# A change to a kernel

A Trainium2 kernel in raw Bass. Each change is traced through the code before it is run; then its result is given, and at the end why.

## The inputs

From the reference program:

~~~python
D_MODEL = 1024
BATCH = 1
SEQ = 256
DEPTH = 2
HEAD_DIM = 64
FOX_HEADS = 8
SB_HEADS = 8
DIFF_HEADS = 4
DIFF_VDIM = 2 * HEAD_DIM
FOX_WIDTH = FOX_HEADS * HEAD_DIM
SB_WIDTH = SB_HEADS * HEAD_DIM
DIFF_QK_WIDTH = DIFF_HEADS * 2 * HEAD_DIM
DIFF_V_WIDTH = DIFF_HEADS * DIFF_VDIM
BRANCH_WIDTH = 512
N_BRANCHES = 3
Q_BLOCK = 128
FFN_DIM = 3584
N_EXPERTS = 8
TOP_K = 2
RMS_EPS = 1e-6
ALIBI_MAX_BIAS = 8.0
N_DENSE = (DEPTH + 1) // 2
N_MOE = DEPTH // 2
SPLIT_SIZES = (FOX_WIDTH, FOX_WIDTH, FOX_WIDTH, FOX_HEADS,
               SB_WIDTH, SB_WIDTH, SB_WIDTH,
               DIFF_QK_WIDTH, DIFF_QK_WIDTH, DIFF_V_WIDTH,
               N_BRANCHES * D_MODEL)
IN_DIM = sum(SPLIT_SIZES)
kernel_name = 'hybrid_fox_stickbreak_diffattn_moe_block'
_drawn_inputs = setup_inputs
def setup_inputs(seed: int = 0) -> dict:
    key = jax.random.key(seed)
    ks = jax.random.split(key, 20)
    f32 = jnp.float32
    def nrm(k, shape, s):
        return jax.random.normal(k, shape, f32) * s
    return {
        'x': nrm(ks[0], (BATCH, SEQ, D_MODEL), 1.0),
        'c': nrm(ks[1], (BATCH, D_MODEL), 1.0),
        'w_ada': nrm(ks[2], (DEPTH, 2, D_MODEL, 3 * D_MODEL), D_MODEL ** -0.5),
        'b_ada': nrm(ks[3], (DEPTH, 2, 3 * D_MODEL), 0.01),
        'norm_g': 1.0 + nrm(ks[4], (DEPTH, 4, D_MODEL), 0.02),
        'w_in': nrm(ks[5], (DEPTH, D_MODEL, IN_DIM), D_MODEL ** -0.5),
        'fox_f_bias': 2.0 + nrm(ks[6], (DEPTH, FOX_HEADS), 0.5),
        'diff_lambda': nrm(ks[7], (DEPTH, 4, HEAD_DIM), 0.1),
        'diff_subln_g': 1.0 + nrm(ks[8], (DEPTH, DIFF_VDIM), 0.02),
        'w_branch': nrm(ks[9], (DEPTH, N_BRANCHES, BRANCH_WIDTH, D_MODEL), BRANCH_WIDTH ** -0.5),
        'w_out': nrm(ks[10], (DEPTH, D_MODEL, D_MODEL), D_MODEL ** -0.5),
        'ffn_w_gate': nrm(ks[11], (N_DENSE, D_MODEL, FFN_DIM), D_MODEL ** -0.5),
        'ffn_w_up': nrm(ks[12], (N_DENSE, D_MODEL, FFN_DIM), D_MODEL ** -0.5),
        'ffn_w_down': nrm(ks[13], (N_DENSE, FFN_DIM, D_MODEL), FFN_DIM ** -0.5),
        'moe_router': nrm(ks[14], (N_MOE, D_MODEL, N_EXPERTS), D_MODEL ** -0.5),
        'moe_w_gate': nrm(ks[15], (N_MOE, N_EXPERTS, D_MODEL, FFN_DIM), D_MODEL ** -0.5),
        'moe_w_up': nrm(ks[16], (N_MOE, N_EXPERTS, D_MODEL, FFN_DIM), D_MODEL ** -0.5),
        'moe_w_down': nrm(ks[17], (N_MOE, N_EXPERTS, FFN_DIM, D_MODEL), FFN_DIM ** -0.5),
    }
def setup_inputs(seed=0):
    import zlib
    import numpy as np
    out = dict(_drawn_inputs(seed))
    spreads = {}
    factors = {}
    for name, (base, spread) in spreads.items():
        noise = np.random.default_rng([zlib.crc32(name.encode()), seed]).standard_normal(out[name].shape)
        drawn = base * np.exp(spread * noise) if base else spread * noise
        out[name] = __import__('jax').numpy.asarray(drawn.astype(out[name].dtype))
    for name, factor in factors.items():
        out[name] = (out[name] * factor).astype(out[name].dtype)
    return out
~~~

## The kernel

This version passes the check below. Parts that the changes do not touch are left out, as marked.

~~~python
import math
from contextlib import ExitStack
import concourse.bass as bass
from concourse import mybir
F32 = mybir.dt.float32
F32R = mybir.dt.float32r
I32 = mybir.dt.int32
ACT = mybir.ActivationFunctionType
ALU = mybir.AluOpType
AX = mybir.AxisListType
P = 128
D = 1024
SEQ = 256
TILES = SEQ // P
KC = D // P
HEAD = 64
NE = 8
FFN = 3584
NB = 512
UC = 2
FB = FFN // NB
HALF = D // NB
FOX, SB, DIFF = range(3)
# ... lines 24 to 26 left out
RAW = 6
SPLIT = 4
# ... lines 29 to 39 left out
MAX_OVER = 3
WIDE = 1024
UNIT = UC * WIDE
MOE_RAW = 6
FT = 4
# ... lines 45 to 48 left out
MOE_SIZE = [UNIT // 2 if f == FT - 1 else UNIT for _, f in MOE_ORDER for _ in range(4)]
# ... lines 50 to 60 left out
UNITS = []
for _j, (_kind, _n, _c) in enumerate(JOBS[:-2]):
    _k = 4 if _kind == "br" else KC
    UNITS += [(_j, c, c == 0, c + UC == _k) for c in range(0, _k, UC)]
for _lo in (0, 4):
# ... lines 66 to 81 stand in the diff
        late = HEADS[k][0] == DIFF
        ev += [(at, "scores", k), (at + 1, "exp", k), (at + 3 + late, "probsT", k), (at + 5 + late, "values", k)]
        if late:
            ev.append((at + 2, "combine", k))
        elif HEADS[k][0] == FOX:
            ev.append((at + 2, "norm", k))
# ... lines 88 to 95 stand in the diff
    order = {"evac": 0, "gates": 0, "merge": 0, "values": 2, "probsT": 3, "oT": 4, "pair": 6, "scores": 6}
# ... lines 97 to 104 stand in the diff
ADA_MIX = {0: [(1, 1), (1, 0), (0, 2), (1, 2)], 1: [(3, 1), (3, 0), (2, 2), (3, 2)]}
MIX_PIECES = 4 * KC
# ... lines 107 to 111 left out
def build(nc, x, c, w_ada, b_ada, norm_g, w_in, fox_f_bias, diff_lambda, diff_subln_g, w_branch,
# ... lines 113 to 115 left out
    with ctx:
        def sb(name, shape, dt=F32, into=ctx):
            line = LINE if name in FED_TO_PE else ALIGN
            gap = -(-(-nc.sbuf_base // 32) * 32) % line
            if gap:
                into.enter_context(nc.sbuf_tensor(f"before_{name}", [P, gap // 4], F32))
            return into.enter_context(nc.sbuf_tensor(name, shape, dt))
        def sem(name):
            return ctx.enter_context(nc.semaphore(name))
# ... lines 125 to 127 left out
        hT_hi = sb("hT_hi", [P, KC, SEQ], F32R, into=token_stack)
        hT_lo = sb("hT_lo", [P, KC, SEQ], F32R, into=token_stack)
# ... lines 130 to 139 left out
        ada_sum = sb("ada_sum", [P, 4, D])
        ada_bias = sb("ada_bias", [P, D])
        mod_col = sb("mod_col", [P, 2, KC])
        g_col = sb("g_col", [P, KC, 4])
        diag = sb("diag", [P, TILES, P])
        full = sb("full", [P, 2, UC, SEQ])
# ... lines 146 to 148 left out
        g_post = sb("g_post", [P, D])
        c_col = sb("c_col", [P, KC])
        c_silu = sb("c_silu", [P, KC])
        ident = sb("ident", [P, P])
        ident_r = sb("ident_r", [P, P], F32R)
        ones = sb("ones", [P, P])
# ... lines 155 to 165 left out
        mix = ExitStack()
# ... lines 167 to 172 left out
        probsT = sb("probsT", [P, 2, 3 * P], into=mix)
        soft = sb("soft", [P, 2, 3 * P], into=mix)
        stay = sb("stay", [P, 3 * P], into=mix)
        tail = sb("tail", [P, 3 * P], into=mix)
# ... lines 177 to 202 stand in the diff
        start_stack.close()
        spare_stack = ExitStack()
# ... lines 205 to 233 left out
        own_sel = sb("own_sel", [P, TILES, P], F32R, into=moe_stack)
        expert_f = sb("expert_f", [P, 16], into=moe_stack)
# ... lines 236 to 241 stand in the diff
        out_rows = nc.dram_tensor("out_rows", [(NE + MAX_OVER) * P, D], F32, kind="Internal").ap()
        BLANK = ([(slot_rows, b) for b in range(NE + MAX_OVER + 1)]
                 + [(out_rows, NE - 1 + j) for j in range(MAX_OVER + 1)])
        ps = ctx.enter_context(nc.psum_tensor("ps", [P, 8, NB], F32))
        psT = ps[:, 6]
        psO = ps[:, 7]
        raw_landed = [sem(f"raw_landed{i}") for i in range(RAW)]
        moe_landed = [sem(f"moe_landed{i}") for i in range(MOE_RAW)]
# ... lines 250 to 262 stand in the diff
        hT_filled, hT_half, hT_ready = sem("hT_filled"), sem("hT_half"), sem("hT_ready")
# ... lines 264 to 292 left out
        full_by_act, full_by_dve = sem("full_by_act"), sem("full_by_dve")
# ... lines 294 to 303 left out
        MIX_AT = [0, MIX_UNITS + PASS_UNITS]
# ... lines 305 to 346 left out
        def moe_w(i):
            s = i % SPLIT
            pair = (hi_wide[:, s], lo_wide[:, s]) if s < SPLIT // 2 else (
                w_hi_more[:, s - SPLIT // 2], w_lo_more[:, s - SPLIT // 2])
            return [w[:, 0:MOE_SIZE[i]] for w in pair]
        def moe_steps(f, pas):
            return pas * FT + (FB + f)
# ... lines 354 to 360 stand in the diff
            elif kind == "out":
                w, at = w_out[layer], NB * col
            elif kind == "gl":
                w, at = w_in[layer], W_OFF["gl"] + n * D + NB * col
# ... lines 365 to 371 stand in the diff
        def y_block(s, i, t):
            c = i if s % 2 else 1 - i
# ... lines 374 to 379 stand in the diff
            bank = ([[6, 7, 0, 2], [1, 3, 6, 7]] if s == 1 else [[4, 5, 6, 7], [2, 3, 4, 5]])[t][b]
            return ps[:, bank, 0:SEQ].rearrange("p (c k) -> p c k", k=P)
# ... lines 382 to 406 left out
        def by_tile(hT, c0=0, nc_=KC):
            return hT[:, c0:c0 + nc_, :].rearrange("p c (t k) -> p t c k", t=TILES)
        def ada_rows(s):
            return w_ada[s // 2, s % 2].rearrange("(p k) n -> k p n", k=KC)
# ... lines 411 to 418 left out
        def _(sp):
            def load_unit(u, src):
# ... lines 421 to 423 left out
                sp.dma_start(slot, src).then_inc(raw_landed[s], 16)
            def load_piece(p, s, part, c0):
# ... lines 426 to 428 left out
                row = w[c0] if isinstance(c0, int) else w[bass.ds(c0, 1)].rearrange("o p n -> p (o n)")
                sp.dma_start(ada_piece[:, p[0] % ADA], row[:, part * D:(part + 1) * D]
                             ).then_inc(ada_landed[p[0] % ADA], 16)
            def load_bias(k, s, part):
                sp.wait_ge(bias_used, k)
                sp.dma_start(ada_bias[0:1, :], b_ada[s // 2, s % 2:s % 2 + 1, part * D:(part + 1) * D]
                             ).then_inc(bias_landed, 16)
            def load_g(s):
# ... lines 437 to 452 stand in the diff
                                     ).then_inc(small_landed, 16)
                        sp.dma_start(dl[:], diff_lambda[layer:layer + 1].partition_broadcast(P)
                                     ).then_inc(small_landed, 16)
                        sp.dma_start(subln[:], diff_subln_g[layer:layer + 1, :].partition_broadcast(P)
# ... lines 457 to 463 stand in the diff
                        if p % KC == 0:
                            load_bias(BIAS0[2 * layer] + p // KC, s, part)
# ... lines 466 to 473 stand in the diff
            def ffn(u0, w_gate, w_up, w_down):
                def wide(at, step, w, cols):
                    for k in range(4):
                        load_unit((u0 + at + k, step), chunks(w)[:, UC * k:UC * (k + 1), cols])
                def down(at, step, f):
                    rows = w_down.rearrange("(f r) n -> f r n", r=NB)
                    rows = rows[f] if isinstance(f, int) else rows[bass.ds(f, 1)].rearrange("o r n -> (o r) n")
# ... lines 481 to 518 left out
            def moe(pas, e, begun=0):
                first = isinstance(pas, int) and pas == 0
                for i in range(begun, MOE_UNITS):
# ... lines 522 to 525 left out
                    src = moe_source(i, e)
                    sp.dma_start(moe_raw(i).rearrange("p (c n) -> p c n", n=src.shape[2]), src
                                 ).then_inc(moe_landed[i % MOE_RAW], 16)
                    if i == 12 and not first:
                        sp.wait_ge(out_copied, pas)
                        sp.wait_ge(rows_zeroed, 16 * len(BLANK))
# ... lines 532 to 537 left out
                    if i == 20:
                        if not first:
                            sp.wait_ge(out_stored, pas * 16)
# ... lines 541 to 548 stand in the diff
                    for part, tile in enumerate((ada_bias, g_post)):
                        sp.dma_start(tile[0:1, :], b_ada[0, 0:1, part * D:(part + 1) * D]).then_inc(bias_landed, 16)
# ... lines 551 to 558 left out
            for i in range(MOE_RAW // 2):
                src = moe_source(i, 0)
# ... lines 561 to 579 left out
        def _(pool):
# ... lines 581 to 586 left out
            own(nc.gpsimd.affine_select(out=ident[:], in_=ident[:], compare_op=ALU.not_equal, fill=1.0,
                                        base=0, pattern=[[-1, P]], channel_multiplier=1))
            own(nc.gpsimd.affine_select(out=tri[:], in_=ones[:], compare_op=ALU.is_ge, fill=0.0,
                                        base=0, pattern=[[1, P]], channel_multiplier=-1))
            nc.gpsimd.affine_select(out=tri_strict[:], in_=ones[:], compare_op=ALU.is_gt, fill=0.0,
                                    base=0, pattern=[[1, P]], channel_multiplier=-1).then_inc(consts_ready, 1)
# ... lines 593 to 600 stand in the diff
                own(nc.gpsimd.memset(cum[:], 0.0))
                own(nc.gpsimd.memset(key_rows[:], 1.0))
                own(nc.gpsimd.affine_select(out=key_rows[:], in_=key_rows[:], compare_op=ALU.is_ge, fill=0.0,
                                            base=-16, pattern=[[0, 1]], channel_multiplier=1))
                own(nc.gpsimd.affine_select(out=key_rows[:], in_=key_rows[:], compare_op=ALU.is_ge, fill=0.0,
                                            base=31, pattern=[[0, 1]], channel_multiplier=-1))
# ... lines 607 to 647 left out
        def _(pe):
# ... lines 649 to 715 left out
            def of(hi, lo):
                return lambda t, c: (hi[:, c, t * P:(t + 1) * P], lo[:, c, t * P:(t + 1) * P])
# ... lines 718 to 732 left out
            ada_rows_summed = ada_sum.rearrange("p a n -> p (a n)")
            def column_sum(s, i, tile, part, blocks=range(KC)):
                for k in blocks:
# ... lines 736 to 744 stand in the diff
                    last = mm(ps[:, 0, (KC + k) * 4:(KC + k + 1) * 4], g_pre[:, k * P:(k + 1) * P], ident[:, 0:4],
                              start=True, stop=True)
                last.then_inc(g_turned, 1)
            def on_zeros(bank, n):
                for _ in range(n):
                    mm(ps[:, bank], zero_r[:, 0:P], zero_r[:], start=True, stop=True)
# ... lines 751 to 769 left out
            def mixer(layer):
# ... lines 771 to 911 left out
                def diff_values(k):
                    hd = HEADS[k][1]
                    pe.wait_ge(t_read, uses0 + T_AT[("probsT", k)] + 1)
                    pe.wait_ge(o_ready, heads0 + k)
                    if hd == 0:
                        pe.wait_ge(job_read, job_reads(layer, 3 * DIFF))
                    for b in range(TILES):
                        o = diff_out(k, b)
                        for s in range(b + 1):
# ... lines 921 to 932 stand in the diff
                            event(ev.pop(0))
                        continue
                    if i == MIX_UNITS - 4:
                        pe.wait_ge(mT_ready, 2 * layer + 2)
                        event(ev.pop(0))
# ... lines 938 to 944 stand in the diff
                        if before >= 0:
                            if JOBS[before][0] == "br":
                                pe.wait_ge(merged_ready, merges(layer, before))
                            else:
                                pe.wait_ge(job_read, job_reads(layer, before))
                        if j in (9, 10):
                            pe.wait_ge(scale_ready, 2 * (2 * layer + 1) + j - 8)
                        if kind == "br" and n == DIFF:
                            pe.wait_ge(t_read, uses0 + T_AT[("oT", 1)] + 1)
                        elif kind == "br":
                            pe.wait_ge(o_ready, heads0 + 8 * (n + 1))
                    if kind == "out" and opens:
                        pe.wait_ge(mT_ready, 2 * layer + 1)
# ... lines 958 to 965 stand in the diff
                            event(ev.pop(0))
                    banks = [ps[:, b0], ps[:, b0 + 1]]
                    if kind in "qk":
                        turned_unit((MIX_AT[layer] + i, 0), banks, c0, opens, closes, half_way)
# ... lines 970 to 973 left out
            def ffn(u0):
                tiles = range(TILES)
                gates = [ps[:, 4 + t] for t in tiles]
# ... lines 977 to 1097 left out
            def add_last():
                for t in range(TILES):
# ... lines 1100 to 1104 left out
                    for b in range(HALF):
                        pe.wait_ge(last_lo, b + 1)
                        cols = slice(WIDE + b * NB, WIDE + (b + 1) * NB)
# ... lines 1108 to 1118 left out
            pe.wait_ge(consts_ready, 1)
            pe.wait_ge(rows_blank, 1)
# ... lines 1121 to 1133 stand in the diff
            def turn_raw(t):
                pe.wait_ge(gate_ready, 3)
                pe.wait_ge(x_ready, 5 + t)
                for k in range(KC):
                    last = nc.tensor.transpose(raw_x(t, k // 4)[:, k % 4], xs[:, t, k * P:(k + 1) * P], ident[:])
                    if k % 4 == 3:
                        last.then_inc(hT_filled, 1)
            def logits(t, half):
                pe.wait_ge(hT_ready, raw_left(t, half) + 1)
# ... lines 1143 to 1172 left out
        def _(act):
# ... lines 1174 to 1182 left out
            def split_to(n):
                while done[0] < n:
                    split((done[0], 0))
                    done[0] += 1
# ... lines 1187 to 1205 left out
            def square_rows(s, t):
                if s:
                    act.wait_ge(x_ready, 2 * (s - 1) + t + 1)
                elif t == 0:
                    act.wait_ge(x_landed, 16)
                own(go(mod_junk[:], xs[:, t], ACT.Square, accum_out=stat[:, 10 + t:11 + t]))
                own(go(stat[:, 12 + t:13 + t], stat[:, 10 + t:11 + t], ACT.Ln, bias=eps_col[:, 0:1],
                       scale=1.0 / D))
                go(stat[:, 14 + t:15 + t], stat[:, 12 + t:13 + t], ACT.Exp, scale=-0.5).then_inc(rstd_ready, 1)
# ... lines 1215 to 1260 left out
            def last_close():
                for t in range(TILES):
                    for b in range(HALF):
# ... lines 1264 to 1266 left out
                        act.sem_inc(block_squared, 1)
                        if b == 0:
                            own(go(stat[:, 4 + t:5 + t], stat[:, 2 * t:2 * t + 1], ACT.Identity,
                                   bias=eps_col[:, 0:1], scale=1.0 / D))
                    own(go(stat[:, 6 + t:7 + t], stat[:, 2 * t + 1:2 * t + 2], ACT.Ln, bias=stat[:, 4 + t:5 + t],
                           scale=1.0 / D))
# ... lines 1273 to 1297 stand in the diff
            def mixer(layer):
# ... lines 1299 to 1305 stand in the diff
                        act.wait_ge(small_landed, 64 * (layer + 1))
                        go(wff_split[:, :, 0], wff[:], ACT.Copy).then_inc(wff_half, 1)
                    elif what == "ff":
                        act.wait_ge(t_filled, uses0 + T_AT[e[1:]] + 1)
                        act.wait_ge(gates_blank, layer + 1)
                        go(cumT[0:16, :], psT[0:16, 0:SEQ], ACT.Copy).then_inc(t_read, 1)
                    elif what == "consts":
# ... lines 1313 to 1316 left out
                        go(mask_r[:], maskf.rearrange("p (m k) -> p m k", m=2), ACT.Copy).then_inc(mask_ready, 1)
                    elif what == "logf":
# ... lines 1319 to 1321 left out
                        go(fgate[:, 2], fgate[:, 1], ACT.Ln, bias=one_col[:, 0:1]).then_inc(fsoft_ready, 1)
                    elif what == "lam":
                        act.wait_ge(lam_a, layer + 1)
                        go(lam[:, 2:4], lam[:, 0:2], ACT.Exp).then_inc(lam_b, 1)
                    elif what == "cumT":
                        act.wait_ge(t_filled, uses0 + T_AT[e[1:]] + 1)
                        go(cumT[:], psT[:, 0:SEQ], ACT.Copy).then_inc(t_read, 1)
                    elif what == "evac":
# ... lines 1330 to 1336 stand in the diff
                            go(values_in[:, n % 2], src, ACT.Copy).then_inc(job_read, 1)
                        else:
                            go(qkT[:, n % 2, "qk".index(kind)].rearrange("p (a c) k -> p a (c k)", a=2), src, ACT.Copy,
                               scale=HEAD ** -0.5 if kind == "q" else 1.0).then_inc(job_read, 1)
# ... lines 1341 to 1348 left out
                    elif what == "exp":
                        k = e[2]
                        branch = HEADS[k][0]
                        before = k - 1 if branch == DIFF else k - 2
# ... lines 1353 to 1384 left out
                    elif what == "gates":
                        _, _, n, col = e
# ... lines 1387 to 1390 left out
                        go(staged[:], ps[:, pair(j):pair(j) + 2], ACT.Sigmoid).then_inc(job_read, 1)
                    elif what == "mergedT":
                        half = e[2]
                        act.wait_ge(mT_filled, 2 * layer + half + 1)
                        dst = by_tile(hT_hi, 4 * half, 4)
                        for t in range(TILES):
# ... lines 1397 to 1403 stand in the diff
            def ffn(u0):
                gates, ups = ps[:, 4:6], ps[:, 6:8]
                def silu(f, at, step):
                    act.wait_ge(unit_used, place((u0 + at, step)))
                    if not isinstance(f, int):
                        act.wait_ge(act_done, f)
                    go(gate_s[:], gates, ACT.Silu).then_inc(silu_done, 1)
# ... lines 1411 to 1429 left out
            def moe(pas, last_one=False):
# ... lines 1431 to 1500 left out
                go(xg_hi[:], xg_full, ACT.Copy).then_inc(xg_half, 1)
                splits(46, 48)
            def result(n):
                act.wait_ge(unit_used, n * MOE_UNITS + FFN_AT[1])
                act.wait_ge(out_free, n)
                go(half_rows(e_out), ps[:, 0:2], ACT.Copy).then_inc(out_copied, 1)
            act.wait_ge(c_landed, 16)
            go(c_silu[:], c_col[:], ACT.Silu).then_inc(c_ready, 1)
# ... lines 1509 to 1515 stand in the diff
            ffn(FFN_AT[0])
# ... lines 1517 to 1523 left out
            for t in range(TILES):
                go(h[:, t], xs[:, t], ACT.Copy, scale=stat[:, 14 + t:15 + t]).then_inc(xhat_ready, 1)
# ... lines 1526 to 1550 left out
        def _(dve):
# ... lines 1552 to 1560 left out
            def split_to(n):
                while done[0] < n:
                    split((done[0], 0))
                    done[0] += 1
# ... lines 1565 to 1583 left out
            def scale(s, i):
                dve.wait_ge(mod_summed, 2 * s + i + 1)
                sums = ps[:, sums_bank(s, i), i * KC:(i + 1) * KC]
                if i == 0:
                    stt(mod_col[:, 0], sums, 1.0, g_col[:, :, s], ALU.add, ALU.mult).then_inc(scale_ready, 1)
                else:
                    copy(mod_col[:, 1], sums).then_inc(scale_ready, 1)
# ... lines 1591 to 1664 left out
            def last_close():
                dve.wait_ge(gate_ready, 4)
                def scaled(t, b):
                    cols = slice(b * NB, (b + 1) * NB)
                    own(tt(h[:, t, cols], ps[:, 4 + 2 * t + b], mod_gate[:, cols], ALU.mult))
                for t in range(TILES):
                    for b in range(HALF):
                        dve.wait_ge(block_squared, 2 * t + b + 1)
# ... lines 1673 to 1693 stand in the diff
                heads0, uses0 = NH * layer, NT * layer
                base = MIX_AT[layer]
                def event(e):
# ... lines 1697 to 1701 left out
                    elif what == "ffback":
                        dve.wait_ge(t_filled, uses0 + T_AT[e[1:]] + 1)
                        tt(fgate[:, 0], psT[:, 0:16].rearrange("p (t n) -> p t n", t=TILES),
                           f_bias[:].unsqueeze(1).to_broadcast([P, TILES, 8]), ALU.add).then_inc(fpre_ready, 1)
# ... lines 1706 to 1799 left out
                    elif what == "merge":
# ... lines 1801 to 1807 stand in the diff
                            tt(dst, br, staged[:], ALU.mult).then_inc(merged_ready, 1)
                        else:
                            own(tt(staged[:], br, staged[:], ALU.mult))
                            tt(dst, dst, staged[:], ALU.add).then_inc(merged_ready, 1)
# ... lines 1812 to 1817 left out
                    elif what == "mergedT":
                        half = e[2]
                        dve.wait_ge(mT_half, 2 * layer + half + 1)
                        for t in range(TILES):
                            last = tt(by_tile(hT_lo, 4 * half, 4)[:, t],
                                      ps[:, 4 + 2 * half + t].rearrange("p (c k) -> p c k", k=P),
                                      by_tile(hT_hi, 4 * half, 4)[:, t].bitcast(F32), ALU.subtract)
                        last.then_inc(mT_ready, 1)
                limit = base + MIX_UNITS
# ... lines 1827 to 1833 stand in the diff
                        s, part = ADA_MIX[layer][p // KC]
# ... lines 1835 to 1837 left out
            def ffn(u0):
# ... lines 1839 to 1842 left out
                def product(f, at, step):
                    dve.wait_ge(silu_done, f + 1)
                    dve.wait_ge(unit_used, place((u0 + at, step)))
# ... lines 1846 to 2019 left out
            def rows_of_slots():
# ... lines 2021 to 2032 left out
                copy(row_i[:], row_f[:]).then_inc(row_ready, 1)
            def last_result():
                for b in range(HALF):
                    cols = slice(WIDE + b * NB, WIDE + (b + 1) * NB)
# ... lines 2037 to 2042 left out
            dve.sem_inc(rows_blank, 1)
# ... lines 2044 to 2069 stand in the diff
            done[0] = FFN_AT[0] + PASS_UNITS
            seam(1, MIX_AT[1])
# ... lines 2072 to 2080 left out
            last.then_inc(full_by_dve, 1)
# ... lines 2082 to 2099 left out
def kernel(**inputs):
# ... lines 2101 to 2106 left out
    for name in _INS:
        a = _np.ascontiguousarray(inputs[name])
        arrays[f"in_{name}_dram"] = a
        args.append(nc.dram_tensor(f"in_{name}_dram", a.shape, _mybir.dt.from_np(a.dtype), kind="ExternalInput").ap())
    for i, (shape, dtype) in enumerate(_OUTS):
        dt = _mybir.dt.from_np(_np.dtype(dtype))
        args.append(nc.dram_tensor(f"out_{i}_dram", shape, dt, kind="ExternalOutput").ap())
# ... lines 2114 to 2116 left out
~~~

## The check

Each version is built for the chip and then run in the instruction-level simulator with its race detector on. The run must end, and the outputs must be finite and agree with the reference within bounds. A version can fail by a data race, a semaphore race, a deadlock, NaN or inf, wrong values, a read of memory that it has not written, or a refusal by the build. The simulator fills memory that was never written with NaN and refuses most reads of bytes that still belong to an earlier tile. The race detector takes semaphore waits and drains, with what follows from them, as order. Queue order serves between TensorE's matmuls and transposes, except in the row-tile case below; on another engine it does not order a compute instruction's write after an earlier compute instruction's read, whatever the distance. It also counts as data races, when nothing orders them, two engines on one PSUM bank and 32-partition quadrant, reads included; two matmuls from different row tiles of one tiling mode into one bank and quadrant; and two Pool instructions in which different Q7 cores both read or both write the same 16 partitions, the cores being counted from each operand's start partition. A wait on an engine's compute instruction covers its earlier compute instructions. Most reads of SBUF or PSUM bytes last written under another tensor's name are refused, padding included.

## Change 1, to the kernel above

~~~diff
--- before.py
+++ after.py
@@ -66,16 +66,23 @@
     for _c in range(HALF):
         UNITS += [(len(JOBS) - 2 + _c, c, c == 0, c + UC == KC) for c in (_lo, _lo + UC)]
 assert len(UNITS) == MIX_UNITS
-JOB_END = {u[0]: i for i, u in enumerate(UNITS)}
+FIRST_UNITS = 12
+EARLY = [u for lo in (0, KC // 2) for u in UNITS[:FIRST_UNITS] if lo <= u[1] < lo + KC // 2]
+UNITS = [EARLY + UNITS[FIRST_UNITS:], UNITS]
+JOB_END = [{u[0]: i for i, u in enumerate(units)} for units in UNITS]
 HEADS = [(FOX, h) for h in range(8)] + [(SB, h) for h in range(8)] + [(DIFF, h) for h in range(4)]
 PAIR_AT = [13, 16, 19, 22] + [26, 29, 32, 35]
 SCORE_AT = [at + half for at in PAIR_AT for half in range(2)] + [39, 42, 45, 48]
-def mixer_events():
-    ev = [(0, "wff"), (3, "ff"), (3.5, "ffback"), (4, "logf"), (4, "lam"), (5, "lam2"), (6, "consts"),
-          (7, "cum"), (10, "cumT")]
+def mixer_events(layer):
+    if layer:
+        ev = [(0, "wff"), (3, "ff"), (3.5, "ffback"), (4, "logf"), (4, "lam"), (5, "lam2"), (6, "consts"),
+              (7, "cum"), (10, "cumT")]
+    else:
+        ev = [(5, "wff"), (6.5, "ff"), (7, "ffback"), (8, "logf"), (8, "lam"), (8, "lam2"), (9, "consts"),
+              (9.5, "cum"), (10.5, "cumT")]
     for n in range(3):
-        e = 12 * n
-        ev += [(e + (4 if n == 2 else 3), "evac", 3 * n), (e + 7, "evac", 3 * n + 1), (e + 11, "evac", 3 * n + 2)]
+        for j in range(3 * n, 3 * n + 3):
+            ev.append((JOB_END[layer][j] + (j == 3 * DIFF), "evac", j))
     for pair, at in enumerate(PAIR_AT):
         ev.append((at, "pair", 2 * pair))
     for k, at in enumerate(SCORE_AT):
@@ -88,8 +95,8 @@
     ev += [(55, "diffnorm"), (56, "diffscale"), (60, "oT", 0), (62, "oT", 1)]
     for n in range(3):
         for c in range(HALF):
-            ev.append((JOB_END[9 + 4 * n + 2 * c], "gates", n, c))
-            ev.append((JOB_END[9 + 4 * n + 2 * c + 1], "merge", n, c))
+            ev.append((JOB_END[layer][9 + 4 * n + 2 * c], "gates", n, c))
+            ev.append((JOB_END[layer][9 + 4 * n + 2 * c + 1], "merge", n, c))
     ev += [(69, "mergedT", 0), (73, "mergedT", 1)]
     ev += [(at + part / 2, "mod", i, part) for i, at in enumerate(MOD_AT) for part in range(KC // UC)]
     ev.append((GATE_AT, "gate"))
@@ -97,8 +104,10 @@
     return sorted(ev, key=lambda x: (x[0], 2.5 if x[1:] == ("evac", 6) else order.get(x[1], 1)))
 GATE_AT = MIX_UNITS - 4
 MOD_AT = [32, 36.5]
-EVENTS = mixer_events()
-T_USES = [e[1:] for e in EVENTS if e[1] in ("ff", "ffback", "cum", "cumT", "probsT", "oT")]
+EVENTS = [mixer_events(layer) for layer in range(2)]
+T_USES, T_USES_LATER = [[e[1:] for e in events if e[1] in ("ff", "ffback", "cum", "cumT", "probsT", "oT")]
+                        for events in EVENTS]
+assert T_USES == T_USES_LATER
 T_AT = {key: i for i, key in enumerate(T_USES)}
 NT = len(T_USES)
 NH = len(HEADS)
@@ -177,26 +186,27 @@
         dist_r = sb("dist_r", [P, 3 * P], F32R, into=mix)
         slope_r = sb("slope_r", [P, 4, P], F32R, into=mix)
         mask_r = sb("mask_r", [P, 2, P], F32R, into=mix)
+        cum_mov = sb("cum_mov", [P, 3 * P], F32R, into=mix)
+        wff_split = sb("wff_split", [P, KC, 2, 8], F32R, into=mix)
+        fgate = sb("fgate", [P, 4, TILES, 8], into=mix)
+        cum_split = sb("cum_split", [P, TILES, 16], F32R, into=mix)
+        hstat = sb("hstat", [P, 4, 12], into=mix)
+        dstat = sb("dstat", [P, 2, 8], into=mix)
+        behind_start = sb("behind_start", [P, P, 2], into=mix)
         maskf = sb("maskf", [P, 2 * P], into=mix)
         distf = sb("distf", [P, 3 * P], into=mix)
         zeros = sb("zeros", [P, SEQ], into=mix)
         wff = sb("wff", [P, KC, 8], into=mix)
-        wff_split = sb("wff_split", [P, KC, 2, 8], F32R, into=mix)
         f_bias = sb("f_bias", [P, 8], into=mix)
-        fgate = sb("fgate", [P, 4, TILES, 8], into=mix)
         cum = sb("cum", [P, TILES, P], into=mix)
         cumT = sb("cumT", [P, SEQ], into=mix)
         gate_sum = sb("gate_sum", [P, 8], into=mix)
-        cum_mov = sb("cum_mov", [P, 3 * P], F32R, into=mix)
         cum_sel = sb("cum_sel", [P, 8, P], F32R, into=mix)
-        cum_split = sb("cum_split", [P, TILES, 16], F32R, into=mix)
         own_rows = sb("own_rows", [P, 8], into=mix)
         key_rows = sb("key_rows", [P, 1], into=mix)
         dl = sb("dl", [P, 4, HEAD], into=mix)
         lam = sb("lam", [P, 8], into=mix)
         subln = sb("subln", [P, P], into=mix)
-        hstat = sb("hstat", [P, 4, 12], into=mix)
-        dstat = sb("dstat", [P, 2, 8], into=mix)
         mix.close()
         start_stack = ExitStack()
         ada_start = sb("ada_start", [P, KC, 2, D], into=start_stack)
@@ -236,6 +246,7 @@
         expert_i = sb("expert_i", [P, 16], I32, into=moe_stack)
         moe_stack.close()
         e_out = ada_bias
+        x_kept = h[:, 0].rearrange("p (a n) -> p a n", a=HALF)
         diff_rows = full.rearrange("p t c n -> p t (c n)")
         y_rows = ada_sum.rearrange("p (q t) n -> p q t n", q=2)
         slot_rows = nc.dram_tensor("slot_rows", [(NE + MAX_OVER + 1) * P, D], F32, kind="Internal").ap()
@@ -250,13 +261,14 @@
         hi_ready, lo_ready, unit_used = sem("hi_ready"), sem("lo_ready"), sem("unit_used")
         ada_landed = [sem(f"ada_landed{i}") for i in range(ADA)]
         ada_used, bias_landed, bias_used = sem("ada_used"), sem("bias_landed"), sem("bias_used")
-        start_landed = [sem(f"start_landed{i}") for i in range(KC)]
+        start_landed = [sem(f"start_landed{i}") for i in range(2 * KC)]
         start_used, x_landed, c_landed = sem("start_used"), sem("x_landed"), sem("c_landed")
         small_landed, gpre_landed, gpost_landed = sem("small_landed"), sem("gpre_landed"), sem("gpost_landed")
         router_landed, consts_ready, mixconst_ready = sem("router_landed"), sem("consts_ready"), sem("mixconst_ready")
         mask_ready, c_ready = sem("mask_ready"), sem("c_ready")
         sums_bcast, gate_ready, scale_ready = sem("sums_bcast"), sem("gate_ready"), sem("scale_ready")
         mod_summed = sem("mod_summed")
+        first_summed, first_scaled, x_saved = sem("first_summed"), sem("first_scaled"), sem("x_saved")
         rows_blank, xhat_ready, g_turned = sem("rows_blank"), sem("xhat_ready"), sem("g_turned")
         y_squared, y_scaled, y_done = sem("y_squared"), sem("y_scaled"), sem("y_done")
         rstd_ready, x_ready, diag_ready = sem("rstd_ready"), sem("x_ready"), sem("diag_ready")
@@ -354,7 +366,7 @@
         def chunks(w):
             return w.rearrange("(c p) n -> p c n", p=P)
         def unit_source(layer, i):
-            j, c0, _, _ = UNITS[i]
+            j, c0, _, _ = UNITS[layer][i]
             kind, n, col = JOBS[j]
             if kind == "br":
                 w, at = w_branch[layer, n], NB * col
@@ -365,7 +377,9 @@
             else:
                 w, at = w_in[layer], W_OFF[f"{kind}{n}"]
             return chunks(w)[:, c0:c0 + UC, at:at + NB]
-        def pair(j):
+        def pair(j, layer=1):
+            if layer == 0 and j == 2:
+                return 4
             return (j % 2) * 2 if j < len(JOBS) - 2 else 2 * JOBS[j][2]
         def half_rows(tile, n0=0):
             return tile.rearrange("p (a n) -> p a n", a=HALF)
@@ -374,6 +388,12 @@
             return ps[:, 2 * c + t], slice(c * NB, (c + 1) * NB)
         def sums_bank(s, i):
             return [i, 2 - 2 * i, 6 + i, 2 - 2 * i][s]
+        def first_bank(half, pair_):
+            return 6 * half + pair_
+        def half_cols(half):
+            return slice(half * NB, (half + 1) * NB)
+        def kept_x(k):
+            return x_kept[:, (k - 4) // UC, (k % UC) * SEQ:(k % UC + 1) * SEQ]
         def turned_x(k):
             return ps[:, 4 + k // UC, (k % UC) * SEQ:(k % UC + 1) * SEQ]
         def turned_pair(s, t, b):
@@ -437,16 +457,18 @@
                 if s:
                     sp.wait_ge(gate_ready, s)
                 else:
-                    sp.wait_ge(start_used, 2 * KC)
+                    sp.wait_ge(start_used, 4 * KC)
                 sp.dma_start(g_post[:], rows_of_g(s // 2, 2 * (s % 2) + 1)).then_inc(gpost_landed, 16)
+            def load_start(half, k):
+                rows = ada_rows(0)[k][:, 0:2 * D].rearrange("p (a n) -> p a n", a=2)
+                sp.dma_start(ada_start[:, k, :, half_cols(half)], rows[:, :, half_cols(half)]
+                             ).then_inc(start_landed[half * KC + k], 16)
             def mixer(layer):
                 p = 0
                 for i in range(MIX_UNITS):
                     if i == RAW:
                         if layer:
                             sp.wait_ge(y_squared, 8)
-                        else:
-                            sp.wait_ge(start_used, 2 * KC)
                         sp.dma_start(wff[:], chunks(w_in[layer])[:, :, W_OFF["ff"]:W_OFF["ff"] + 8]
                                      ).then_inc(small_landed, 16)
                         sp.dma_start(f_bias[:], fox_f_bias[layer:layer + 1, :].partition_broadcast(P)
@@ -457,7 +479,7 @@
                                      ).then_inc(small_landed, 16)
                         if layer == 0:
                             sp.dma_start(wr[:], chunks(moe_router[0])).then_inc(router_landed, 16)
-                    if i == RAW + 4:
+                    if i == 2 * RAW + 4:
                         load_g(2 * layer)
                     while p < MIX_PIECES and PIECE_AT[p] + PIECE_LEAD <= i:
                         s, part = ADA_MIX[layer][p // KC]
@@ -466,8 +488,11 @@
                         load_piece((PIECE0[2 * layer] + p, 0), s, part, p % KC)
                         p += 1
                     load_unit((MIX_AT[layer] + i, 0), unit_source(layer, i))
-                    if layer == 0 and i % 5 == 4 and i // 5 < len(BLANK):
-                        rows, b = BLANK[i // 5]
+                    if layer == 0 and 1 <= i < 1 + KC // 2:
+                        for k in (2 * i - 2, 2 * i - 1):
+                            load_start(1, k)
+                    if layer == 0 and i >= 16 and i % 4 == 0:
+                        rows, b = BLANK[i // 4 - 4]
                         sp.dma_start(rows[b * P:(b + 1) * P].rearrange("p (a n) -> p a n", a=HALF),
                                      zero_r[:].bitcast(F32).unsqueeze(1).to_broadcast([P, HALF, NB])
                                      ).then_inc(rows_zeroed, 16)
@@ -541,8 +566,7 @@
                         sp.sem_inc(out_free, 1)
             sp.dma_start(c_col[:], c.rearrange("b (p k) -> p (b k)", p=P)).then_inc(c_landed, 16)
             for k in range(KC):
-                sp.dma_start(ada_start[:, k], ada_rows(0)[k][:, 0:2 * D].rearrange(
-                    "p (a n) -> p a n", a=2)).then_inc(start_landed[k], 16)
+                load_start(0, k)
                 if k == 0:
                     sp.wait_ge(consts_ready, 1)
                     sp.wait_ge(rows_blank, 1)
@@ -593,8 +617,6 @@
             for layer in range(2):
                 if layer:
                     pool.wait_ge(y_squared, 8)
-                else:
-                    pool.wait_ge(start_used, 2 * KC)
                 own(nc.gpsimd.memset(cumT[:], 0.0))
                 nc.gpsimd.tensor_tensor(gate_sum[:], ident[:, 0:8], ident[:, 8:16], ALU.add).then_inc(gates_blank, 1)
                 own(nc.gpsimd.memset(zeros[:], 0.0))
@@ -736,9 +758,15 @@
                     last = mm(ps[:, sums_bank(s, i), i * KC + k:i * KC + k + 1],
                               tile[:, part * D + k * P:part * D + (k + 1) * P], ones[:, 0:1], start=True, stop=True)
                 return last
-            def first_modulation(i):
-                pe.wait_ge(start_used, 2 * KC - 1 + i)
-                column_sum(0, i, ada_rows_summed, 1 - i).then_inc(mod_summed, 1)
+            def first_sums(half):
+                pe.wait_ge(start_used, 2 * KC * (half + 1))
+                for pair_ in range(2):
+                    for i in range(2):
+                        for k in range(4 * half + UC * pair_, 4 * half + UC * pair_ + UC):
+                            last = mm(ps[:, first_bank(half, pair_), i * KC + k:i * KC + k + 1],
+                                      ada_rows_summed[:, (1 - i) * D + k * P:(1 - i) * D + (k + 1) * P], ones[:, 0:1],
+                                      start=True, stop=True)
+                    last.then_inc(mod_summed if half else first_summed, 1)
             def turn_g():
                 pe.wait_ge(gpre_landed, 16)
                 for k in range(KC):
@@ -921,12 +949,12 @@
                             last = mm(o, probsT[:, k % 2, (b + s) * P:(b + s + 1) * P],
                                       values_in[:, DIFF % 2, s, hd * P:(hd + 1) * P], start=s == 0, stop=s == b)
                     last.then_inc(values_done, 1)
-                ev = list(EVENTS)
+                ev, units = list(EVENTS[layer]), UNITS[layer]
                 if layer:
                     banks = [ps[:, pair(0)], ps[:, pair(0) + 1]]
                     first_units(2, [((MIX_AT[1] + i, 0), banks, of(hT_hi, hT_lo), c0)
-                                    for i, (_, c0, _, _) in enumerate(UNITS[:4])])
-                for i, (j, c0, opens, closes) in enumerate(UNITS):
+                                    for i, (_, c0, _, _) in enumerate(units[:4])])
+                for i, (j, c0, opens, closes) in enumerate(units):
                     kind, n, col = JOBS[j]
                     if layer and i < 4:
                         while ev and ev[0][0] == i:
@@ -938,7 +966,7 @@
                         assert not ev
                         last_units(2 * layer, [
                             ((MIX_AT[layer] + i + m, 0), [ps[:, pair(jm) + t] for t in range(TILES)],
-                             of(hT_hi, hT_lo), cm, m % 2 == 1) for m, (jm, cm, _, _) in enumerate(UNITS[-4:])])
+                             of(hT_hi, hT_lo), cm, m % 2 == 1) for m, (jm, cm, _, _) in enumerate(units[-4:])])
                         return
                     if opens:
                         before = j - 2
@@ -958,8 +986,11 @@
                     if kind == "out" and c0 == 4:
                         pe.wait_ge(mT_ready, 2 * layer + 2)
                     sta = of(oT_hi[:, n % 2], oT_lo[:, n % 2]) if kind == "br" else of(hT_hi, hT_lo)
-                    b0 = pair(j)
-                    if j == 0:
+                    b0 = pair(j, layer)
+                    if layer == 0 and i == FIRST_UNITS // 2:
+                        pe.wait_ge(x_saved, 1)
+                        first_sums(1)
+                    if layer == 0 and i < FIRST_UNITS:
                         before_first(c0)
                     def half_way():
                         while ev and ev[0][0] < i:
@@ -1121,13 +1152,12 @@
             on_zeros(1, 14)
             for k in range(KC):
                 pe.wait_ge(start_landed[k], 16)
-                on_zeros(1, 4)
+                on_zeros(1, 2)
                 if k == 2:
                     turn_g()
                 if k == 5:
                     turn_rows()
-            for i in range(2):
-                first_modulation(i)
+            first_sums(0)
             mixer(0)
             ffn(FFN_AT[0])
             mixer(1)
@@ -1273,25 +1303,25 @@
                     go(stat[:, 8 + t:9 + t], stat[:, 6 + t:7 + t], ACT.Exp, scale=-0.5).then_inc(rstd_ready, 1)
             def modulated(out, rows, k):
                 return go(out, rows, ACT.Identity, bias=mod_col[:, 1, k:k + 1], scale=mod_col[:, 0, k:k + 1])
-            def first_norm():
-                for t in range(TILES):
-                    square_rows(0, t)
-                split_to(1)
-                act.wait_ge(scale_ready, 2)
-                for b in range(KC // UC):
+            def first_norm(half):
+                x_of = kept_x if half else turned_x
+                for b in (2 * half, 2 * half + 1):
                     if b % 2 == 0:
-                        act.wait_ge(hT_filled, b + 1)
-                        if b:
-                            act.wait_ge(hT_ready, b - 1)
+                        act.wait_ge(scale_ready if half else first_scaled, 1)
+                        if half:
+                            act.wait_ge(hT_ready, 1)
+                        else:
+                            act.wait_ge(hT_filled, 1)
                         for k in range(UC):
-                            last = modulated(full[:, b % 2, k], turned_x(UC * b + k), UC * b + k)
+                            last = modulated(full[:, 0, k], x_of(UC * b + k), UC * b + k)
                         last.then_inc(full_by_act, 1)
-                        act.wait_ge(full_by_act, b // 2 + 1)
+                        act.wait_ge(full_by_act, half + 1)
                     else:
-                        act.wait_ge(full_by_dve, b // 2 + 1)
+                        act.wait_ge(full_by_dve, half + 1)
                     go(hT_hi[:, UC * b:UC * b + UC], full[:, b % 2], ACT.Copy).then_inc(hT_half, 1)
-                    if b < 2:
-                        split_to(2 + b)
+            def keep_x():
+                act.wait_ge(hT_filled, KC // UC)
+                go(x_kept, ps[:, 6:8], ACT.Copy).then_inc(x_saved, 1)
             def first_block(i):
                 act.wait_ge(moe_landed[i], moe_landings(i, 0))
                 go(moe_w(i)[0], moe_raw(i), ACT.Copy).then_inc(hi_ready, 1)
@@ -1299,7 +1329,7 @@
                 heads0, uses0 = NH * layer, NT * layer
                 base = MIX_AT[layer]
                 def job_wait(j):
-                    act.wait_ge(unit_used, base + JOB_END[j] + 1)
+                    act.wait_ge(unit_used, base + JOB_END[layer][j] + 1)
                 def event(e):
                     what = e[1]
                     if what == "wff":
@@ -1330,7 +1360,7 @@
                         j = e[2]
                         kind, n, _ = JOBS[j]
                         job_wait(j)
-                        src = ps[:, pair(j):pair(j) + 2]
+                        src = ps[:, pair(j, layer):pair(j, layer) + 2]
                         if kind == "v":
                             if n == DIFF:
                                 act.wait_ge(values_done, heads0 + 8)
@@ -1397,7 +1427,7 @@
                             last = go(dst[:, t], ps[:, 4 + 2 * half + t].rearrange("p (c k) -> p c k", k=P), ACT.Copy)
                         last.then_inc(mT_half, 1)
                 limit = base + MIX_UNITS
-                for e in EVENTS:
+                for e in EVENTS[layer]:
                     split_to(min(base + int(e[0]) + 1 + AHEAD, limit))
                     event(e)
                 split_to(limit)
@@ -1509,7 +1539,14 @@
             act.wait_ge(consts_ready, 1)
             go(ident_r[:], ident[:], ACT.Copy)
             use_exp_ln()
-            first_norm()
+            for t in range(TILES):
+                square_rows(0, t)
+            split_to(1)
+            first_norm(0)
+            split_to(2)
+            keep_x()
+            split_to(FIRST_UNITS // 2 + 1)
+            first_norm(1)
             mixer(0)
             use_exp_ln()
             seam(0, FFN_AT[0])
@@ -1673,21 +1710,41 @@
                         scaled(t, b)
                     dve.wait_ge(rstd_ready, 15 + t)
                     stt(xs[:, t], h[:, t], stat[:, 8 + t:9 + t], xs[:, t], ALU.mult, ALU.add).then_inc(x_ready, 1)
-            def first_norm():
-                dve.wait_ge(scale_ready, 2)
-                for b in range(KC // UC):
-                    if b % 2 == 0:
-                        dve.wait_ge(hT_filled, b + 2)
-                        if b:
-                            dve.wait_ge(hT_ready, b)
-                        for k in range(UC):
-                            own(modulated(full[:, 1, k], turned_x(UC * b + UC + k), UC * b + UC + k))
-                        dve.sem_inc(full_by_dve, 1)
+            def start_sums(half, k):
+                cols = half_cols(half)
+                dve.wait_ge(start_landed[half * KC + k], 16)
+                if k == 0:
+                    dve.wait_ge(bias_landed, 32)
+                for i, (part, row) in enumerate(((1, g_post), (0, ada_bias))):
+                    if k:
+                        dve.wait_ge(start_used, 2 * (half * KC + k - 1) + i + 1)
+                    stt(ada_sum[:, part, cols], ada_start[:, k, part, cols], c_silu[:, k:k + 1],
+                        ada_sum[:, part, cols] if k else row[:, cols], ALU.mult, ALU.add).then_inc(start_used, 1)
+            def first_scale(half):
+                for pair_ in range(2):
+                    b = 2 * half + pair_
+                    blocks = slice(UC * b, UC * b + UC)
+                    bank = ps[:, first_bank(half, pair_)]
+                    dve.wait_ge(mod_summed if half else first_summed, pair_ + 1)
+                    own(stt(mod_col[:, 0, blocks], bank[:, blocks], 1.0, g_col[:, blocks, 0], ALU.add, ALU.mult))
+                    copy(mod_col[:, 1, blocks], bank[:, KC + UC * b:KC + UC * b + UC]
+                         ).then_inc(scale_ready if half else first_scaled, 1)
+            def first_norm(half):
+                b = 2 * half + 1
+                if half:
+                    dve.wait_ge(scale_ready, 2)
+                    dve.wait_ge(hT_ready, 2)
+                    dve.wait_ge(x_saved, 1)
+                else:
+                    dve.wait_ge(first_scaled, 2)
+                    dve.wait_ge(hT_filled, 2)
+                for k in range(UC):
+                    own(modulated(full[:, 1, k], (kept_x if half else turned_x)(UC * b + k), UC * b + k))
+                dve.sem_inc(full_by_dve, 1)
+                for b in (2 * half, 2 * half + 1):
                     dve.wait_ge(hT_half, b + 1)
                     tt(hT_lo[:, UC * b:UC * b + UC], full[:, b % 2], hT_hi[:, UC * b:UC * b + UC].bitcast(F32),
                        ALU.subtract).then_inc(hT_ready, 1)
-                    if b < 2:
-                        split_to(2 + b)
             def modulated(out, rows, k):
                 return ts(out, rows, mod_col[:, 0, k:k + 1], mod_col[:, 1, k:k + 1], ALU.mult, ALU.add)
             def mixer(layer):
@@ -1801,7 +1858,7 @@
                         _, _, n, col = e
                         j = 9 + 4 * n + 2 * col + 1
                         dve.wait_ge(job_read, job_reads(layer, j - 1))
-                        dve.wait_ge(unit_used, base + JOB_END[j] + 1)
+                        dve.wait_ge(unit_used, base + JOB_END[layer][j] + 1)
                         br = ps[:, pair(j):pair(j) + 2]
                         dst = h[:, :, col * NB:(col + 1) * NB]
                         if n == 0:
@@ -1827,7 +1884,7 @@
                 p = 0
                 for i in range(MIX_UNITS):
                     split_to(min(base + i + 1 + AHEAD, limit))
-                    for e in EVENTS:
+                    for e in EVENTS[layer]:
                         if int(e[0]) == i:
                             event(e)
                     while p < MIX_PIECES and PIECE_AT[p] <= i:
@@ -2044,26 +2101,26 @@
             dve.wait_ge(c_ready, 1)
             dve.wait_ge(consts_ready, 1)
             for k in range(KC):
-                dve.wait_ge(start_landed[k], 16)
-                if k == 0:
-                    dve.wait_ge(bias_landed, 32)
-                for i, (part, row) in enumerate(((1, g_post), (0, ada_bias))):
-                    if k:
-                        dve.wait_ge(start_used, 2 * (k - 1) + i + 1)
-                    stt(ada_sum[:, part], ada_start[:, k, part], c_silu[:, k:k + 1],
-                        ada_sum[:, part] if k else row[:], ALU.mult, ALU.add).then_inc(start_used, 1)
-                if k == 0:
-                    dve.wait_ge(start_used, 2)
-                    dve.sem_inc(bias_used, 2)
-                if k == 3:
+                start_sums(0, k)
+                if k == 4:
                     for t in range(TILES):
                         diagonal(0, t)
                     dve.wait_ge(g_turned, 1)
                     own(copy(g_col[:], ps[:, 0, 4 * KC:8 * KC].rearrange("p (k a) -> p k a", a=4)))
             split_to(1)
-            for i in range(2):
-                scale(0, i)
-            first_norm()
+            first_scale(0)
+            first_norm(0)
+            split_to(2)
+            for k in range(KC):
+                start_sums(1, k)
+                if k == 0:
+                    dve.wait_ge(start_used, 2 * KC + 2)
+                    dve.sem_inc(bias_used, 2)
+                if k % 2 == 1:
+                    split_to(3 + k // 2)
+            split_to(FIRST_UNITS // 2 + 1)
+            first_scale(1)
+            first_norm(1)
             mixer(0)
             seam(0, FFN_AT[0])
             ffn(FFN_AT[0])
~~~

### Trace

1. The diff, in order.
   - `UNITS` becomes one list per layer. Layer 0 starts with `EARLY`. `JOB_END` and `EVENTS` become per layer.
   - `mixer_events(0)` places the early T uses later, and `evac` is placed from `JOB_END`. `T_USES` is asserted equal across layers.
   - The mix stack is reordered, and `behind_start` (1 KiB per partition) is padding against `ada_start`.
   - `x_kept` is a view of `h[:, 0]`.
   - `start_landed` grows from 8 to 16 semaphores. `first_summed`, `first_scaled` and `x_saved` are new.
   - `pair(j, layer)` gives banks 4 and 5 to job 2 in layer 0. `first_bank` uses 0, 1 and then 6, 7.
   - SP: `load_start` by halves, the `start_used` waits before `wff` removed, `load_g` at unit 16, blank stores at units 16, 20 and so on.
   - Pool: its `start_used` wait is removed.
   - PE: `first_sums`, the per-layer unit list, `first_sums(1)` at unit 6, and `before_first` for 12 units.
   - ACT and DVE: `first_norm` by halves, `keep_x`, `start_sums`, `first_scale`.

2. The new unit order. The first three jobs have `_k` = 8 and UC = 2, so they make 12 units. `EARLY` filters on c < 4, then on c >= 4. Layer 0 units by (job, c0): 0:(0,0), 1:(0,2), 2:(1,0), 3:(1,2), 4:(2,0), 5:(2,2), 6:(0,4), 7:(0,6), 8:(1,4), 9:(1,6), 10:(2,4), 11:(2,6). `opens` travels with the tuple, so it is true at units 0, 2 and 4. Layer 0 `JOB_END` is 7, 9, 11 for jobs 0, 1, 2. In layer 1 it is 3, 7, 11. Job 6 ends at 27, and 27 + 1 = 28 equals the old 24 + 4. These counts agree.

3. T uses. Layer 0 has ff 6.5, ffback 7, cum 9.5, cumT 10.5, and layer 1 has 3, 3.5, 7, 10. The order is the same and `probsT` follows in both, so the assertion holds.

4. Blank stores. `BLANK` has (8+3+1) + 4 = 16 entries. There are 36 q/k/v units, 24 gate units, 12 branch units and 8 output units, so MIX_UNITS = 80. Units 16, 20, ..., 76 give indices 0 to 15. All 16 are issued and none is out of range.

5. First half of the start. `load_start(0, k)` writes columns 0:512 of both parts. `start_sums(0, k)` waits on `start_landed[k]` and adds 2 per k, so `start_used` is 16 after k = 7. PE's `first_sums(0)` waits for 2*8*1 = 16 and writes banks 0 and 1, one increment of `first_summed` each. Does DVE's earlier read of bank 0 for `g_col` meet PE's new write? That copy stands in the k = 4 trip under `own`, before the increments that reach 16. Closed. `first_scale(0)` reads bank 0 at `first_summed` 1 and bank 1 at 2, while PE is on the other bank or beyond.

6. x in banks 4 to 7. ACT reads bank 4 for k 0, 1 and DVE reads bank 5 for k 2, 3. `keep_x` waits `hT_filled` >= 4, copies banks 6 and 7 into `x_kept`, and increments `x_saved`. PE waits for `x_saved` 1 before `first_sums(1)` writes banks 6 and 7. DVE waits for it before reading `kept_x`. These orders close.

7. Second-half loads. SP issues `load_start(1, k)` after units 1 to 4, two at a time: k = 0..7. They write columns 512:1024, disjoint from half 0, so no reuse wait is needed. DVE's `start_sums(1, k)` takes `start_used` to 32. `load_g` at unit 16 waits for 32, which DVE can reach without PE's second sums as long as its intervening splits proceed. The last split before `first_scale(1)` is of unit 6, which with SPLIT = 4 needs the slot of unit 2 free. PE can finish units 0 to 3, so that is met.

8. The reordered SBUF. ACT's writes to names left before `behind_start` that overlap `ada_start`, such as `wff_split`, stand in events after `first_norm(1)`, which follows `start_used` 32 through `mod_summed` and `scale_ready`. The printed Pool writes (`cumT`, `gate_sum`, `zeros`, `cum`, `key_rows`) and SP's `wff` and `f_bias` come after the padding. Whether the padding crosses the 64 KiB of `ada_start` depends on sizes in left-out lines.

9. PE at layer 0, by hand. Units 0 and 1: job 0, banks 0 and 1. Unit 2: job 1 opens, `before` = -1, no wait. Unit 3 follows. Unit 4 is (2, 0) with `opens` true. `before = j - 2` gives 0, so `if before >= 0:` is taken. `JOBS[0]` is a q, k or v job, as `evac` covers jobs 0 to 8, so it is no branch and the line is `pe.wait_ge(job_read, job_reads(layer, before))`, that is job 0 of layer 0.
   Does the bank change spare this wait? `pair(2, 0)` returns 4, but the wait is taken on job numbers and precedes `b0 = pair(j, layer)`. The diff leaves that condition as it was.

10. Who can raise `job_read`? `job_reads` itself is left out. In the passing code job 2 took banks 0 and 1 after job 0, and this wait guarded ACT's read of them, so its value for job 0 must require job 0's evacuation: at least 1. The printed increments are in `evac` and `gates` on ACT. ACT first has to leave `first_norm(1)`, whose opening wait is `scale_ready` 1. `scale_ready` comes from DVE's `first_scale(1)`, which waits on `mod_summed`. `mod_summed` comes from `first_sums(1)` on PE at `i == FIRST_UNITS // 2`, unit 6. PE stands at unit 4.

11. Even without that link, job 0's `evac` calls `job_wait(0)`: `unit_used` >= base + 7 + 1 = 8. PE has completed units 0 to 3 and so at most 4. PE at unit 4 waits for the evacuation of a job whose last units are 6 and 7, behind it in PE's own stream. The engine queue cannot pass the wait, and no other engine does PE's units. The cycle closes on every schedule.

12. Other places. The 11 added semaphores are not a total that can be formed, though the Trainium skill's overview gives 256 per core. In layer 1, job 2 opens at unit 8 with job 0 ending at 3, so the same wait is satisfiable there. Layer 0's job 3 waits for job 1 and job 4 for job 2, both in order.

13. Ranking. The wait at unit 4 is certain and comes before any output. The padding extent and semaphore count are only unseen totals. The steps up to unit 4 show no race. The forecast is a hang: PE waiting for `job_read`, ACT for `scale_ready`, DVE for `mod_summed`.

Verdict before the run: it deadlocks (chance of passing: 3 in 100).

### Result

The version deadlocked.

~~~text
DeadlockException: Deadlock detected!
simulate(): machine quiescent with 21 timeline(s) still parked — deadlock:
  core 0 I-101: parked on SemWait { wait: SyncWait { sync_type: semaphore, id: 117, ant_name: Some("ada_used"), wait_mode: sem_ge_imm, wait_value: Some(1), wait_reg: None }, receive_overhead_ns: 0 }
  core 0 I-10561: parked on SemWait { wait: SyncWait { sync_type: semaphore, id: 150, ant_name: Some("mod_summed"), wait_mode: sem_ge_imm, wait_value: Some(1), wait_reg: None }, receive_overhead_ns: 7 }
  core 0 I-1999: parked on SemWait { wait: SyncWait { sync_type: semaphore, id: 184, ant_name: Some("t_read"), wait_mode: sem_ge_imm, wait_value: Some(4), wait_reg: None }, receive_overhead_ns: 35 }
[cut]
~~~

## Trying a fix

Steps 9 to 11 found it: PE holds at unit 4 on `job_reads` of job 0, whose units 6 and 7 lie behind. The `mod_summed` >= 1 wait is DVE's `first_scale(1)`; `t_read` >= 4 and `ada_used` >= 1 likely follow. The cut message omits PE's line.

~~~diff
--- before.py
+++ after.py
@@ -970,5 +970,5 @@
                         return
                     if opens:
-                        before = j - 2
+                        before = j - 2 if layer or j > 2 else -1
                         if before >= 0:
                             if JOBS[before][0] == "br":
~~~

Job 2 of layer 0 opens in banks 4 and 5, so it needs the reads of x there, not job 0's evacuation. `hT_ready` 2 follows both reads, and `before_first` likely waits for it. PE then reaches `first_sums(1)`. Job 4 still waits for job 2, after job 0 on ACT. Left-out parts remain a risk: `before_first` over 12 units, the first scores in banks 4 and 5, and the padding. Chance of passing: 77 in 100.

The patched version passed the check.

The run confirms that job 0's guard at unit 4 was the fault; the patched version was not run on a chip. The patch cures it: job 2 of layer 0 does not use banks 0 and 1, and every other opening wait stays. It gives up no part of the change. That `hT_ready` 2 is waited for in `before_first` was a guess at left-out lines, marked "likely", as was what the `t_read` and `ada_used` waits follow.

## Why change 1 failed

The deciding rule comes from the code: no wait may need work queued behind it on the same engine. Before the change, job 0 had closed at unit 3 when job 2 opened at unit 8, so the guard was always within reach. A chip would hang too: the Trainium skill's page on debugging hangs lists unsatisfiable semaphore waits as a cause.

The trace in hindsight. Steps 9 to 11 decided it. Recounted, 36 + 24 + 12 + 8 = 80 units, 16 blank stores and 8 + 3 = 11 new semaphores hold. The value of `job_reads` rested on a left-out line; step 11 argued from the printed `job_wait` instead, and the outcome agrees. The patched version's pass settles, for the build and the simulator, the two open doubts of steps 8 and 12, the reach of the padding and the semaphore total.

To carry over. When a change reorders the units of several jobs or moves a job to other banks, recheck each opening wait against the new closing unit of the job it names, and see whether that unit is still ahead of the wait in the same engine's stream.
